# Hybrid layer: SSD scan, forget-gated attention, output projection, convolutional gated FFN

A Trainium2 kernel in Tile, and a series of changes to it. Each change is traced through the code, then its result is given.

The kernel takes 2048 prompt tokens and 128 sample tokens, as 17 tiles of 128, through projections, an SSD scan, attention with forget gates, an output projection and a gated feed-forward block. Weights and activations are split by `split` into a high and a low `F32R` part, and `mm3` sums three matmuls of such parts per `k` in PSUM. Intermediate results pass through DRAM tiles: `ssd_chunk` stores slices 0 to 3 of `mix_d`, the attention phases store slices 4 to 7, `out_proj` reads all eight and stores `h_d`, and `prep` reads `h_d`. Four names, `dma`, `dW`, `dS` and `dA`, stand for general loads, weight loads, stores and activation loads on the sync and scalar queues. Tile dependencies and the slots of each tag order the engines and the DMAs; the code writes no semaphore itself.

## The inputs

The reference program's inputs, by name, type and shape:

~~~text
x_prompt: float32 [1, 2048, 1024]
x_sample: float32 [8, 16, 1024]
cache_fox_k: float32 [1, 8, 512, 8, 64]
cache_fox_v: float32 [1, 8, 512, 8, 64]
cache_fox_logf: float32 [1, 8, 512, 8]
state_ssd: float32 [1, 8, 8, 64, 128]
state_ssd_conv: float32 [1, 8, 3, 1024]
state_ffn_conv: float32 [1, 8, 2, 5632]
norm1_g: float32 [1, 1024]
w_in: float32 [1, 1024, 3088]
ssd_conv_w: float32 [1, 4, 1024]
ssd_conv_b: float32 [1, 1024]
ssd_dt_bias: float32 [1, 8]
ssd_a_log: float32 [1, 8]
ssd_d: float32 [1, 8]
ssd_norm_g: float32 [1, 512]
fox_f_bias: float32 [1, 8]
w_out: float32 [1, 1024, 1024]
norm2_g: float32 [1, 1024]
w_up: float32 [1, 1024, 5632]
ffn_conv_w: float32 [1, 3, 5632]
ffn_conv_b: float32 [1, 5632]
w_down: float32 [1, 2816, 1024]
final_norm_g: float32 [1024]
~~~

## The kernel

This version passes the check below. Parts that the changes do not touch are left out, as marked.

~~~python
from contextlib import ExitStack
import concourse.bass as bass
import concourse.tile as tile
from concourse import mybir
from concourse.masks import make_identity
from concourse._compat import with_exitstack
F32 = mybir.dt.float32
F32R = mybir.dt.float32r
BF16 = mybir.dt.bfloat16
AF = mybir.ActivationFunctionType
ALU = mybir.AluOpType
AX = mybir.AxisListType
PSUM = bass.MemoryType.PSUM
DRAM = bass.MemoryType.DRAM
P = 128
D = 1024
KT = D // P
SEQ = 2048
NB = 8
NT = 16
PAST = 512
TOK = SEQ + NB * NT
NTILE = TOK // P
SMP = NTILE - 1
H = 8
HD = 64
FF = 2816
NFF = FF // P
EPS = 1e-6
NEG = -1.0e30
C_Z, C_X, C_DT, C_Q, C_K, C_V, C_F = 0, 512, 1536, 1544, 2056, 2568, 3080
PAD1 = 4
PAD2 = 2
NPART = 4
FPARTS = [
    [(0, 384, False), (384, 768, False)],
    [(768, 1152, False), (1152, 1536, False)],
    [(1536, 1920, False), (1920, 2048, True)],
]
GRP = 2
KB = 5
YB = 9
XB = 1
QB = 4
PB = 4
def win_width(w, pad, spad):
    return pad + (w[1] - w[0]) + ((spad + NT) * NB if w[2] else 0)
def win_tiles(w):
    return [c for c in range(w[0] // P, w[1] // P)] + ([SMP] if w[2] else [])
@with_exitstack
def hybrid_step(ctx: ExitStack, tc: tile.TileContext, i: dict, o: dict):
    nc = tc.nc
    V, S, G, T = nc.vector, nc.scalar, nc.gpsimd, nc.tensor
    dma = dW = dS = nc.sync.dma_start
    dA = nc.scalar.dma_start
    ctx.enter_context(nc.allow_non_contiguous_dma(reason="small layout moves"))
    dram = ctx.enter_context(tc.tile_pool(name="dram", bufs=1, space=DRAM))
    q1_d = dram.tile([H, 2, HD, SEQ], F32, name="q1_d")
    q2_d = dram.tile([H, 68, SEQ], F32, name="q2_d")
    k1_d = dram.tile([H, 2, HD, SEQ], F32, name="k1_d")
    k2_d = dram.tile([H, 68, SEQ], F32, name="k2_d")
    z_d = dram.tile([NTILE, P, 512], F32, name="z_d")
    xb_d = dram.tile([NTILE, P, 8, P], F32, name="xb_d")
    mix_d = dram.tile([NTILE, P, KT, P], F32, name="mix_d")
    h_d = dram.tile([NTILE, P, D], F32, name="h_d")
    ac_d = dram.tile([NTILE, H, P], F32, name="ac_d")
    st_d = dram.tile([H, 4, 3, 512], F32, name="st_d")
    sf_d = dram.tile([2, NB, H, PAST], F32, name="sf_d")
    kT_d = o["p_fox_kT"]
    const = ctx.enter_context(tc.tile_pool(name="const", bufs=1))
    ident = const.tile([P, P], F32, name="ident")
    make_identity(nc, ident)
    mhalf = const.tile([P, 4], F32, name="mhalf")
    V.memset(mhalf, -0.5)
    B = ExitStack()
    cb = B.enter_context(tc.tile_pool(name="cb", bufs=1, side="right"))
    ones = cb.tile([P, P], F32, name="ones")
    V.memset(ones, 1.0)
    tri = cb.tile([P, P], F32, name="tri")
    G.affine_select(tri, ones, pattern=[[1, P]], compare_op=ALU.is_ge, fill=0.0, base=0, channel_multiplier=-1)
    blkb = cb.tile([P, NB], F32, name="blkb")
    V.tensor_reduce(blkb, ident.rearrange("p (t b) -> p b t", b=NB), op=ALU.add, axis=AX.X)
    blk2 = cb.tile([P, NT, NB], F32, name="blk2")
    V.tensor_copy(blk2, blkb[:, None, :].to_broadcast([P, NT, NB]))
    blk2 = blk2.rearrange("p t b -> p (t b)")
    btri = cb.tile([P, P], F32, name="btri")
    G.affine_select(btri, blk2, pattern=[[1, P]], compare_op=ALU.is_ge, fill=0.0, base=0, channel_multiplier=-1)
    o3 = ones.rearrange("p (b t) -> p b t", t=NT)
    bh3 = cb.tile([P, 8, NT], F32, name="bh3")
    G.affine_select(bh3, o3, pattern=[[-NT, 8], [0, NT]], compare_op=ALU.is_ge, fill=0.0, base=0, channel_multiplier=1)
    G.affine_select(bh3, bh3, pattern=[[NT, 8], [0, NT]], compare_op=ALU.is_ge, fill=0.0, base=NT - 1, channel_multiplier=-1)
    identb = cb.tile([P, P], BF16, name="identb")
    V.tensor_copy(identb, ident)
    maskT = cb.tile([P, P], BF16, name="maskT")
    V.memset(maskT, 0.0)
    G.affine_select(maskT, maskT, pattern=[[-1, P]], compare_op=ALU.is_ge, fill=NEG, base=0, channel_multiplier=1)
    cw1 = cb.tile([P, 8, 5], F32, name="cw1")
    dma(cw1, i["cw1"])
    V.tensor_scalar_mul(cw1, cw1, 0.5)
    g1c = cb.tile([P, KT], F32, name="g1c")
    dma(g1c, i["g1c"])
    b16 = cb.tile([P, 16], F32, name="b16")
    dma(b16[:, 0:8], i["ssd_dt_bias"][0:1, :].to_broadcast([P, 8]))
    dma(b16[:, 8:16], i["fox_f_bias"][0:1, :].to_broadcast([P, 8]))
    abc = cb.tile([P, 8], F32, name="abc")
    dma(abc, i["ssd_a_log"][0:1, :].to_broadcast([P, 8]))
    S.activation(abc, abc, AF.Exp)
    V.tensor_scalar_mul(abc, abc, -1.0)
    dbc = cb.tile([P, 8], F32, name="dbc")
    dma(dbc, i["ssd_d"][0:1, :].to_broadcast([P, 8]))
    ngB = cb.tile([P, 512], F32, name="ngB")
    dma(ngB, i["ssd_norm_g"][0:1, :].to_broadcast([P, 512]))
    cs1 = cb.tile([P, 8, 27], F32, name="cs1")
    dt_t = cb.tile([P, NTILE, 8], F32, name="dt_t")
    acs = cb.tile([P, NTILE, 8], F32, name="acs")
    te = cb.tile([P, NTILE, 8], F32, name="te")
    ea = cb.tile([P, NTILE, 8], F32, name="ea")
    dec = cb.tile([P, 16, 8], F32, name="dec")
    decs = cb.tile([P, NB, 8], F32, name="decs")
    car = cb.tile([P, 8], F32, name="car")
    V.memset(car, 0.0)
    nfs = cb.tile([8, 2, P], F32, name="nfs")
    qTs = cb.tile([P, 4, P], F32, name="qTs")
    kTs = cb.tile([P, 4, P], F32, name="kTs")
    sst = cb.tile([P, 512], F32, name="sst")
    V.memset(sst, 0.0)
    def split(src, hi, lo, heng, leng):
        if heng is S:
            S.copy(hi, src)
        else:
            heng.tensor_copy(hi, src)
        leng.tensor_sub(lo, src, hi.bitcast(F32))
    def rsq(ss, n):
        G.tensor_scalar(ss, ss, 1.0 / n, EPS, op0=ALU.mult, op1=ALU.add)
        G.tensor_tensor(ss, ss, mhalf[:, 0:ss.shape[1]], op=ALU.pow)
    def mm3(ps, whi, wlo, wt, W, n):
        for k in range(n):
            T.matmul(ps[:, :W], whi(k), wt[:, 0, k, :W], start=k == 0, stop=False)
            T.matmul(ps[:, :W], whi(k), wt[:, 1, k, :W], start=False, stop=False)
            T.matmul(ps[:, :W], wlo(k), wt[:, 0, k, :W], start=False, stop=k == n - 1)
    def h3(ap):
        return ap.rearrange("p (h d) -> p h d", h=8)
    def b8(ap):
        return ap.unsqueeze(2).to_broadcast([P, 8, 64])
    A = ExitStack()
    bp = B.enter_context(tc.tile_pool(name="b", bufs=1, side="right"))
    psb = B.enter_context(tc.tile_pool(name="psb", bufs=1, space=PSUM, side="right"))
    ap_ = A.enter_context(tc.tile_pool(name="a", bufs=1, reuse_waits="tile"))
    psa = A.enter_context(tc.tile_pool(name="psa", bufs=1, space=PSUM, reuse_waits="tile"))
    def at(shape, tag, bufs, dt=F32):
        return ap_.tile(shape, dt, tag=tag, name=tag, bufs=bufs)
    def mmt():
        return psa.tile([P, 512], F32, tag="mm", name="mm", bufs=2)
    def tpt():
        return psa.tile([P, 512], F32, tag="tp", name="tp", bufs=1)
    def bt_(shape, tag, bufs, dt=F32):
        return bp.tile(shape, dt, tag=tag, name=tag, bufs=bufs)
    def pss():
        return psb.tile([P, 512], F32, tag="s", name="s", bufs=4)
    sc1 = cb.tile([P, 8, 3, NB], F32, name="sc1")
    s1 = at([P, 512], "xt", XB)[:, 0:192].rearrange("p (k t b) -> p k t b", k=8, b=NB)
    dma(s1, i["st1"])
    for t in range(3):
        for j in range(3 - t):
# ... lines 165 to 174 left out
    for row, v in ((q2_d[:, 64:66], 0), (q2_d[:, 66:68], 1), (k2_d[:, 66:68], 0)):
        for c in range(4):
            dma(row.rearrange("h r k -> r h k")[:, :, c * 512:(c + 1) * 512], cst[:, v:v + 1].to_broadcast([2, H, 512]))
    wins_of = {}
    def part_windows(p):
        t0 = p * 512
        return [(t0, t0 + 256, False), (t0 + 256, t0 + 512, p == 0)]
    def a_head(p, prev):
        res = []
        first = p == 0
        for e, w in enumerate(part_windows(p)):
            W = win_width(w, PAD1, 3)
# ... lines 187 to 198 left out
            for c0, n, col, xsrc in groups:
                N = n * P
                pr = tpt()
                if first:
                    xa = at([P, 2, KT, P], "cmw", 2).rearrange("p c k d -> p c (k d)")
                    dA(xa[:, 0:n], i["xr"][c0:c0 + n].rearrange("c p d -> p c d"))
                xTs = []
                for kk in range(0, KT, 4):
                    xT = at([P, 4, 256], "qk" if first else "xT", 2 if first else 1)
                    if first:
                        dma(xT[:, :, :N], xsrc[:, kk:kk + 4])
                    xTs.append(xT)
                for c in range(n):
# ... lines 212 to 214 left out
                    else:
                        for hf in range(2):
                            xt = at([P, 512], "xt", XB)
                            dA(xt, i["xr"][c0 + c][:, hf * 512:(hf + 1) * 512])
                            S.activation(xt, xt, AF.Square, accum_out=ss[:, hf:hf + 1])
                        V.tensor_add(ss[:, 0:1], ss[:, 0:1], ss[:, 1:2])
# ... lines 221 to 225 left out
                for kk in range(0, KT, 4):
                    xT = xTs[kk // 4]
                    if not first:
                        dma(xT[:, :, :N], xsrc[:, kk:kk + 4])
                    for k in range(4):
                        V.scalar_tensor_tensor(xT[:, k, :N], xT[:, k, :N], g1c[:, kk + k:kk + k + 1], pr[:, :N],
# ... lines 232 to 238 left out
    def gates(p, dtf):
# ... lines 240 to 265 left out
        V.tensor_copy(lf, ld[:, :, 8:16])
        dS(o["logf"][:, 4 * p:4 * p + 4], lf[:, 0:4])
        if p == 0:
            dS(o["logf"][:, SMP], lf[:, 4])
        pc = tpt()
        T.matmul(pc[:, 0:64], tri, ld[:, 0:4].rearrange("p c x -> p (c x)"), start=True, stop=True)
# ... lines 272 to 291 left out
        V.tensor_copy(ar[0:8 * n], pr[0:8 * n, 0:P])
        dS(ac_d[4 * p:4 * p + 4].rearrange("c h p -> (c h) p"), ar[0:32])
        if p == 0:
            dS(ac_d[SMP], ar[32:40])
        nf = at([P, 4, 8], "g_nf", 1)
        for c in range(4):
# ... lines 298 to 301 left out
        for a in range(2):
# ... lines 303 to 306 left out
            V.tensor_copy(fr, pr[0:8])
            dS(k2_d[:, 64 + a, p * 512:(p + 1) * 512], fr)
        if p > 0:
            return
# ... lines 311 to 315 left out
        clf = at([P, 512], "xT", 1)
        dma(clf[:, 0:256], i["clf"])
        pc = tpt()
        T.matmul(pc[:, 0:256], tri, clf[:, 0:256], start=True, stop=True)
# ... lines 320 to 335 left out
        for a in range(4):
            dS(sf_d[a // 2, 4 * (a % 2):4 * (a % 2) + 4].rearrange("b h (c p) -> (b h c) p", p=P), snr[:, a * P:(a + 1) * P])
        ow8 = at([P, 8, NB], "g_ow8", 1)
        V.tensor_mul(ow8, cto.rearrange("p b h -> p h b"), blkb[:, None, :].to_broadcast([P, 8, NB]))
# ... lines 340 to 348 left out
    def a_body(p):
        wins = wins_of[p]
        def proj_tm(src, n, use):
            wm = at([P, 2, KT, 272], "tmw", 1, F32R)
            for e in range(2):
                raw = at([P, 4, 272], "craw", 2)
                dW(raw[:, :, :n], src[:, 4 * e:4 * e + 4])
                split(raw[:, :, :n], wm[:, 0, 4 * e:4 * e + 4, :n], wm[:, 1, 4 * e:4 * e + 4, :n], S, G)
            for w, wt in wins:
# ... lines 358 to 366 left out
        def use_v(half):
            def f(ps, c):
                vt = at([P, 256], "ev", 3)
                S.copy(vt, ps[:, 0:256])
                dS(o["v"][c][:, half * 256:(half + 1) * 256], vt)
                if half == 1:
                    V.tensor_copy(dtf[:, 4 if c == SMP else c % 4], ps[:, 256:272])
            return f
        def use_z(half):
            def f(ps, c):
                th = at([P, 256], "ev", 3)
                S.activation(th, ps[:, 0:256], AF.Tanh, scale=0.5)
                zt = at([P, 256], "ev", 3)
                V.scalar_tensor_tensor(zt, th, 1.0, ps[:, 0:256], op0=ALU.add, op1=ALU.mult)
                dS(z_d[c][:, half * 256:(half + 1) * 256], zt)
            return f
        proj_tm(i["w_tm0"], 272, use_v(1))
        gates(p, dtf)
        proj_tm(i["w_tm"][0], 256, use_v(0))
        def load_cm(ct):
            raw = at([P, 4 * 272], "craw", 2)
            dW(raw[:, 0:D], i["w_cm"][ct])
            wc = at([P, 2, KT, P], "cmw", 2, F32R)
            split(raw[:, 0:D].rearrange("p (k c) -> p k c", c=P), wc[:, 0], wc[:, 1], S, G)
            return wc
        def proj_cm(ct, use):
            wc = load_cm(ct)
            for w, wt in wins:
                W = win_width(w, PAD1, 3)
                ps = mmt()
                mm3(ps, lambda k: wc[:, 0, k, :], lambda k: wc[:, 1, k, :], wt, W, KT)
                use(ps, w, W)
        def use_qk(kind, pair):
            sc = 0.125 if kind == 0 else 1.0
            sp = at([P, 2, 512], "qk", 2, F32R)
            def f(ps, w, W):
# ... lines 403 to 407 left out
                if kind:
                    kf = at([P, 256], "ev", 3)
                    S.copy(kf, src)
                    dS(kT_d[pair, :, w[0]:w[1]], kf)
                if w[2]:
                    S.activation((kTs if kind else qTs)[:, pair], ps[:, W - P:W], AF.Copy, scale=sc)
# ... lines 414 to 416 left out
                for e in range(2):
                    h = 2 * pair + e
                    hi, lo = (sp[e * 64:(e + 1) * 64, a].bitcast(F32) for a in range(2))
                    dS((k1_d if kind else q1_d)[h, 0, :, tt], hi)
                    dS((k1_d if kind else q1_d)[h, 1, :, tt], hi if kind else lo)
                    dS((k2_d if kind else q2_d)[h, 0:64, tt], lo if kind else hi)
            return f
        def use_x(ct):
            def f(ps, w, W):
                n = w[1] - w[0]
                ac = at([P, 384], "cac", 2)
                th = at([P, 384], "cth", 1)
                regs = [(1, 1, 0, n)]
                if w[2]:
                    regs.append((PAD1 + n, NB, n, P))
                off = n + (P if w[2] else 0)
                for a, st, of, cnt in regs:
                    av = ac[:, of:of + cnt]
                    S.activation(av, ps[:, a + 3 * st:a + 3 * st + cnt], AF.Identity, scale=cw1[:, ct, 3:4], bias=cw1[:, ct, 4:5])
                    for j in range(3):
                        V.scalar_tensor_tensor(av, ps[:, a + j * st:a + j * st + cnt], cw1[:, ct, j:j + 1], av,
                                               op0=ALU.mult, op1=ALU.add)
                    if of:
                        V.tensor_add(ac[:, of:of + 24], ac[:, of:of + 24], sc1[:, ct].rearrange("p t b -> p (t b)"))
                S.activation(th[:, :off], ac[:, :off], AF.Tanh)
                V.scalar_tensor_tensor(th[:, :off], th[:, :off], 1.0, ac[:, :off], op0=ALU.add, op1=ALU.mult)
                c0 = w[0] // P
                dS(xb_d[c0:c0 + 2, :, ct, :].rearrange("c p t -> p c t"), th[:, 0:256].rearrange("p (c t) -> p c t", t=P))
                if w[2]:
                    dS(xb_d[SMP, :, ct, :], th[:, 256:384])
                    V.tensor_copy(cs1[:, ct, 3:27], ps[:, W - 24:W])
                if w[1] == SEQ:
                    V.tensor_copy(cs1[:, ct, 0:3], ps[:, W - 3:W])
            return f
        for pair in range(4):
            proj_cm(pair, use_qk(0, pair))
            proj_cm(4 + pair, use_qk(1, pair))
        if p == 0:
            dS(o["s_fox_kT"].rearrange("j p t -> p j t"), kTs)
        for ct in range(8):
            proj_cm(8 + ct, use_x(ct))
        proj_tm(i["w_tm"][1], 256, use_z(0))
        proj_tm(i["w_tm"][2], 256, use_z(1))
        if p == NPART - 1:
            dS(o["conv1"], cs1)
    def ssd_chunk(c):
        smp = c == SMP
        xb = bt_([P, 8, P], "xb", 1)
        dma(xb, xb_d[c])
        zt = bt_([P, 512], "zt", 1)
        dma(zt, z_d[c])
        sg = bt_([P, 8, P], "sg", 1)
        dma(sg.rearrange("p h l -> p (h l)"), ac_d[c:c + 1].rearrange("c h p -> c (h p)").to_broadcast([P, D]))
        for h in range(8):
            V.tensor_scalar(sg[:, h], sg[:, h], acs[:, c, h:h + 1], 0.0, op0=ALU.subtract, op1=ALU.min)
        S.activation(sg, sg, AF.Exp)
        pb = pss()
        for g in range(2):
            T.transpose(pb[:, g * P:(g + 1) * P], xb[:, 4 + g], ident)
        for g in range(2):
            T.matmul(pb[:, 256 + g * P:256 + (g + 1) * P], xb[:, 4 + g], xb[:, 6 + g], start=True, stop=True)
        bs = bt_([P, 512], "bs", 1)
        bt, sc = bs[:, 0:256], bs[:, 256:512].rearrange("p (g l) -> p g l", g=2)
        S.copy(bt, pb[:, 0:256])
        V.tensor_mul(sc, pb[:, 256:512].rearrange("p (g l) -> p g l", g=2),
                     (btri if smp else tri)[:, None, :].to_broadcast([P, 2, P]))
        sg4 = sg.rearrange("p (g h) l -> p g h l", g=2)
        V.tensor_mul(sg4, sg4, sc.unsqueeze(2).to_broadcast([P, 2, 4, P]))
        px = pss()
        for k in range(4):
            T.transpose(px[:, k * P:(k + 1) * P], xb[:, k], ident)
        xd = bt_([P, 512], "xd", 1)
        V.tensor_mul(h3(xd), h3(px), b8(dt_t[:, c]))
        yt = bt_([P, 512], "yt", 1)
        V.tensor_mul(h3(yt), h3(px), b8(dbc))
        xe = bt_([P, 512], "xe", 1)
        G.tensor_mul(h3(xe), h3(xd), b8(te[:, c]))
        py = pss()
        for h in range(8):
            for hf in range(2):
                T.matmul(py[hf * 64:(hf + 1) * 64, h * 64:(h + 1) * 64], sg[:, h, hf * 64:(hf + 1) * 64],
                         xd[:, h * 64:(h + 1) * 64], start=True, stop=True)
        V.tensor_add(yt, yt, py)
        po = pss()
        if not smp:
            for g in range(2):
                T.matmul(po[:, g * 256:(g + 1) * 256], xb[:, 6 + g], sst[:, g * 256:(g + 1) * 256], start=True, stop=True)
            pn = pss()
            for g in range(2):
                T.matmul(pn[:, g * 256:(g + 1) * 256], bt[:, g * P:(g + 1) * P], xe[:, g * 256:(g + 1) * 256], start=True, stop=True)
            V.tensor_mul(h3(sst), h3(sst), b8(dec[:, c]))
            V.tensor_add(sst, sst, pn)
        else:
            for b in range(NB):
                s0 = bt_([P, 512], "yl", 2)
                dma(s0, i["s0T"][b])
                cm = bt_([P, 2, P], "cm", 1)
                V.memset(cm, 0.0)
                V.tensor_copy(cm.rearrange("p g (t b) -> p g t b", b=NB)[:, :, :, b],
                              xb[:, 6:8].rearrange("p g (t b) -> p g t b", b=NB)[:, :, :, b])
                for g in range(2):
                    T.matmul(po[:, g * 256:(g + 1) * 256], cm[:, g], s0[:, g * 256:(g + 1) * 256],
                             start=b == 0 and g == 0, stop=b == NB - 1 and g == 1, skip_group_check=True)
                xeb = bt_([P, 512], "pr", PB)
                V.tensor_scalar_mul(xeb, xe, blkb[:, b:b + 1])
                pn = pss()
                for g in range(2):
                    T.matmul(pn[:, g * 256:(g + 1) * 256], bt[:, g * P:(g + 1) * P], xeb[:, g * 256:(g + 1) * 256],
                             start=True, stop=True)
                V.tensor_mul(h3(s0), h3(s0), b8(decs[:, b]))
                V.tensor_add(s0, s0, pn)
                dS(o["s_ssdT"][b], s0)
        V.tensor_mul(h3(xd), h3(po), b8(ea[:, c]))
        V.tensor_add(yt, yt, xd)
        V.scalar_tensor_tensor(yt, yt, 0.5, zt, op0=ALU.mult, op1=ALU.mult)
        ss = bt_([P, 2], "ss", 2)
        for g in range(2):
            S.activation(xd[:, g * 256:(g + 1) * 256], yt[:, g * 256:(g + 1) * 256], AF.Square, accum_out=ss[:, g:g + 1])
        rsq(ss, 256)
        for g in range(2):
            gs = slice(g * 256, (g + 1) * 256)
            V.scalar_tensor_tensor(yt[:, gs], yt[:, gs], ss[:, g:g + 1], ngB[:, gs], op0=ALU.mult, op1=ALU.mult)
        pt = pss()
        for k in range(4):
            T.transpose(pt[:, k * P:(k + 1) * P], yt[:, k * P:(k + 1) * P], ident)
        S.copy(zt, pt)
        dS(mix_d[c, :, 0:4, :], zt.rearrange("p (k t) -> p k t", t=P))
        if c == SMP - 1:
            dS(o["p_ssdT"], sst)
    k3_pool = []
    def load_k(h, kb, extra=False):
        if extra and k3_pool:
            k12 = k3_pool[0].tile([P, 2, 528], F32R, tag="k12", name="k12", bufs=4)
        else:
            k12 = bt_([P, 2, 528], "k12", KB, F32R)
        cc = slice(kb * 512, (kb + 1) * 512)
        dma(k12[:, 0, 0:512].bitcast(F32), k1_d[h].rearrange("a d k -> (a d) k")[:, cc])
        dma(k12[0:68, 1, 0:512].bitcast(F32), k2_d[h, :, cc])
        return k12
    def load_v(pair, kb):
        vr = bt_([P, 4, P], "v", 2)
        dma(vr, o["v"][4 * kb:4 * kb + 4, :, pair * P:(pair + 1) * P].rearrange("c p d -> p c d"))
        return vr
    def load_q(h, qb):
        q12 = bt_([P, 2, 512], "q12", QB, F32R)
        cc = slice(qb * 512, (qb + 1) * 512)
        dma(q12[:, 0].bitcast(F32), q1_d[h].rearrange("a d k -> (a d) k")[:, cc])
        dma(q12[0:68, 1].bitcast(F32), q2_d[h, :, cc])
        return q12
    def s_phase(h, qb, done):
        q12 = load_q(h, qb)
        nm = bt_([P, 4, 4], "nm", 2)
        dn = bt_([P, 4, 4], "dn", 2)
        for kb in range(qb + 1):
            k12 = load_k(h, kb)
            for qi in range(4):
                W = (qi + 1) * P if kb == qb else 512
                ps = pss()
                qs = slice(qi * P, (qi + 1) * P)
                T.matmul(ps[:, :W], q12[:, 0, qs], k12[:, 0, :W], start=True, stop=False)
                T.matmul(ps[:, :W], q12[0:68, 1, qs], k12[0:68, 1, :W], start=False, stop=kb != qb)
                if kb == qb:
                    T.matmul(ps[:, W - P:W], identb, maskT, start=False, stop=True)
                V.tensor_reduce(nm[:, qi, kb:kb + 1], ps[:, :W], op=ALU.max, axis=AX.X, negate=True)
                S.activation(ps[:, :W], ps[:, :W], AF.Exp, bias=nm[:, qi, kb:kb + 1], accum_out=dn[:, qi, kb:kb + 1])
                yield
        nb = qb + 1
        rd = bt_([P, 3, 4], "rd", 2)
        M = bt_([P, 4], "M", 2)
        if nb > 1:
            V.tensor_reduce(M, nm[:, :, :nb], op=ALU.min, axis=AX.X)
            V.tensor_sub(nm[:, :, :nb], nm[:, :, :nb], M.unsqueeze(2).to_broadcast([P, 4, nb]))
            S.activation(nm[:, :, :nb], nm[:, :, :nb], AF.Exp, scale=-1.0)
            V.tensor_mul(dn[:, :, :nb], dn[:, :, :nb], nm[:, :, :nb])
            V.tensor_reduce(rd[:, 2], dn[:, :, :nb], op=ALU.add, axis=AX.X)
        else:
            V.tensor_copy(M, nm[:, :, 0])
            V.tensor_copy(rd[:, 2], dn[:, :, 0])
        V.reciprocal(rd[:, 2], rd[:, 2])
        mh = bt_([P, 2, 4], "mh", 2, F32R)
        split(M, mh[:, 0], mh[:, 1], V, V)
        V.tensor_copy(rd[:, 0:2], mh.bitcast(F32))
        pt = pss()
        T.transpose(pt[0:12, 0:128], rd.rearrange("p a c -> p (a c)"), ident)
        rr = bt_([12, P], "rr", 2)
        V.tensor_copy(rr, pt[0:12, 0:128])
        dS(st_d[h, qb].rearrange("a (c p) -> (a c) p", p=P), rr)
        dma(q12[66:68, 1].bitcast(F32), st_d[h, qb, 0:2])
        if h % 2 == 0:
            rdb_of[0] = bt_([P, 512], "rdb", 2)
        rdb = rdb_of[0]
        dma(rdb[(h % 2) * 64:(h % 2 + 1) * 64], st_d[h, qb, 2:3].to_broadcast([64, 512]))
        done.append((q12, rdb))
    rdb_of = [None]
    def t_phase(pair, qb, qq, rdb):
        pv = psb.tile([P, 512], F32, tag="pv", name="pv", bufs=1)
        order = [qb] + list(range(qb))
        late = None
        def weigh(vr, jj, of, prs, first, last):
            for e in range(2):
                T.matmul(pv[e * 64:(e + 1) * 64, of:512], vr[:, jj, e * 64:(e + 1) * 64], prs[e][:, :512 - of],
                         start=first, stop=last)
        for kb in order:
            kk = [load_k(2 * pair + e, kb, True) for e in range(2)]
            vr = load_v(pair, kb)
            for jj in range(4):
                of = jj * P if kb == qb else 0
                W = 512 - of
# ... lines 625 to 637 left out
                late = (vr, jj, of, prs, kb == qb and jj == 0, kb == order[-1] and jj == 3)
                yield
        weigh(*late)
        yl = bt_([P, 512], "yl", 2)
        V.tensor_mul(yl, pv, rdb)
        dS(mix_d[4 * qb:4 * qb + 4, :, 4 + pair, :].rearrange("c p t -> p c t"), yl.rearrange("p (c t) -> p c t", t=P))
    def mix_part(p):
        def scores(pair, done):
            for e in range(2):
                yield from s_phase(2 * pair + e, p, done)
        cur = []
        for _ in scores(0, cur):
# ... lines 650 to 660 left out
    def sample_attention():
# ... lines 662 to 676 left out
        HW = (PAST + NT) // 2
# ... lines 678 to 686 left out
        for b in range(NB):
            for a in range(2):
                dma(nfb[32 * a:32 * a + 8, 0:PAST].bitcast(F32), sf_d[a, b])
                V.tensor_copy(nfb[32 * a:32 * a + 8, PAST:], nfs[:, a].rearrange("p (t b) -> p b t", b=NB)[:, b])
            kT, vc = [], []
            for a in range(2):
                kt = bt_([P, 2, PAST + NT], "k12", KB)
                dma(kt[:, :, 0:PAST], i["ckT"][b, 2 * a:2 * a + 2].rearrange("j p k -> p j k"))
                V.tensor_copy(kt[:, :, PAST:], kTs.rearrange("p j (t b) -> p j b t", b=NB)[:, 2 * a:2 * a + 2, b])
                kT += [kt[:, 0], kt[:, 1]]
            vn = bt_([NT, 512], "yl", 2)
            dma(vn, o["v"][SMP].rearrange("(t b) d -> b t d", b=NB)[b])
            for a in range(2):
                vt = bt_([P, 2, 528], "k12", KB)
                dma(vt[:, :, 0:512], i["cv"][b, a * 256:(a + 1) * 256].rearrange("(c p) d -> p c d", p=P))
                vc += [vt[:, 0], vt[:, 1]]
            ps = [pss(), pss()]
# ... lines 704 to 741 left out
        for h in range(H):
            dS(mix_d[SMP, (h % 2) * 64:(h % 2 + 1) * 64, 4 + h // 2, :], ys[:, h])
    def out_weights():
        wo = []
        for k in range(KT):
            raw = op.tile([P, D], F32, tag="raw", name="raw", bufs=2)
            dW(raw, i["w_out"][0, k * P:(k + 1) * P, :])
            w = op.tile([P, 2, D], F32R, tag="wo", name="wo", bufs=KT)
            split(raw, w[:, 0], w[:, 1], S, G)
            wo.append(w)
        return wo
    def out_proj(c):
        mr = op.tile([P, KT, P], F32, tag="raw", name="raw", bufs=2)
        dA(mr, mix_d[c])
        mx = op.tile([P, 2, KT, P], F32R, tag="mx", name="mx", bufs=2)
        split(mr, mx[:, 0], mx[:, 1], S, V)
        y = op.tile([P, D], F32, tag="y", name="y", bufs=1)
        dA(y, i["xr"][c])
        for e in range(2):
            cc = slice(e * 512, (e + 1) * 512)
            ps = pso.tile([P, 512], F32, tag="dn", name="dn")
# ... lines 763 to 766 left out
            V.tensor_add(y[:, cc], y[:, cc], ps)
        dS(h_d[c], y)
    def rms2(xt, gB, dst):
        ss = tp.tile([P, 1], F32, tag="ss", name="ss")
        S.activation(dst, xt, AF.Square, accum_out=ss)
        rsq(ss, D)
        V.scalar_tensor_tensor(dst, xt, ss, gB, op0=ALU.mult, op1=ALU.mult)
    ys_ = {}
    nwin = []
    def prep(w):
        W = win_width(w, PAD2, 2)
        wt = nTp.tile([P, 2, KT, W], F32R, tag="nT", name="nT")
# ... lines 779 to 787 left out
        for c in win_tiles(w):
            col = PAD2 + c * P - w[0] if c != SMP else sb + 2 * NB
            y = yp.tile([P, D], F32, tag="y", name="y")
            dA(y, h_d[c])
            ys_[c] = y
            nt = tp.tile([P, D], F32, tag="nt", name="nt")
            rms2(y, g2B, nt)
            for kk in range(2):
                ptt = pst.tile([P, 4, P], F32, tag="tp", name="tp")
# ... lines 797 to 800 left out
    def load_w(src):
        raw = rp.tile([P, D], F32, tag="raw", name="raw")
        dW(raw, src)
        wr = bp3.tile([P, 2, D], F32R, tag="w", name="wr")
        split(raw, wr[:, 0], wr[:, 1], S, G)
        return wr
    def up(f, wg, ht, base, w, wt):
        W = win_width(w, PAD2, 2)
# ... lines 809 to 811 left out
        for e in range(2):
            ct = f + e * NFF
            ps = psm.tile([P, 512], F32, tag="mm", name="mm")
# ... lines 815 to 819 left out
            ac = tp.tile([P, 512], F32, tag=f"ac{e}", name="ac")
# ... lines 821 to 836 left out
    def down(g, tiles):
        for n, c in enumerate(tiles):
            for e in range(2):
                cc = slice(e * 512, (e + 1) * 512)
                ps = psd.tile([P, 512], F32, tag="dn", name="dn")
                ts_ = slice(n * P, (n + 1) * P)
                for x, (ht, wd) in enumerate(g):
                    T.matmul(ps, ht[:, 0, ts_], wd[:, 0, cc], start=x == 0, stop=False)
                    T.matmul(ps, ht[:, 0, ts_], wd[:, 1, cc], start=False, stop=False)
                    T.matmul(ps, ht[:, 1, ts_], wd[:, 0, cc], start=False, stop=x == len(g) - 1)
                V.tensor_add(ys_[c][:, cc], ys_[c][:, cc], ps)
    def finish(c):
        nt = tp.tile([P, D], F32, tag="nt", name="nt")
        rms2(ys_.pop(c), gfB, nt)
        dS(o["y"][c], nt)
    def ffn_part(x):
        part = FPARTS[x]
# ... lines 854 to 856 left out
        for f0 in range(0, NFF, GRP):
            fs = range(f0, f0 + GRP)
            hts, wgs = {}, {}
            def begin(f):
                hts[f] = bp3.tile([P, 2, len(tiles) * P], F32R, tag="w", name="wr")
                wgs[f] = [load_w(i["w_up"][f + e * NFF]) for e in range(2)]
            def one_up(f, k):
                up(f, wgs[f], hts[f], k * len(win_tiles(part[0])) * P, *wins[k])
# ... lines 865 to 882 left out
        if last:
            dS(o["conv2"], cs2)
        for c in tiles:
            finish(c)
# ... lines 887 to 900 left out
    O = ExitStack()
    op = O.enter_context(tc.tile_pool(name="op", bufs=1, reuse_waits="tile"))
    pso = O.enter_context(tc.tile_pool(name="pso", bufs=3, space=PSUM, reuse_waits="tile"))
    k3 = ExitStack()
    k3_pool.append(k3.enter_context(tc.tile_pool(name="k3", bufs=1, reuse_waits="tile")))
# ... lines 906 to 911 left out
    F = ExitStack()
    one = F.enter_context(tc.tile_pool(name="o3", bufs=1, side="right", reuse_waits="tile"))
    nTp = F.enter_context(tc.tile_pool(name="nT2", bufs=2, side="right", reuse_waits="tile"))
    yp = F.enter_context(tc.tile_pool(name="y3", bufs=YB, side="right", reuse_waits="tile"))
    tp = F.enter_context(tc.tile_pool(name="t3", bufs=2, side="right", reuse_waits="tile"))
    psm = F.enter_context(tc.tile_pool(name="psm3", bufs=3, space=PSUM, side="right", reuse_waits="tile"))
    pst = F.enter_context(tc.tile_pool(name="pst3", bufs=2, space=PSUM, side="right", reuse_waits="tile"))
    g2B = one.tile([P, D], F32, name="g2B")
    dA(g2B, i["norm2_g"][0:1, :].to_broadcast([P, D]))
    for w in FPARTS[0]:
        prep(w)
    for c in range(12, 16):
        out_proj(c)
    gfB = one.tile([P, D], F32, name="gfB")
    dA(gfB, i["final_norm_g"].rearrange("(a d) -> a d", a=1).to_broadcast([P, D]))
    cw2 = one.tile([P, 2 * NFF, 4], F32, name="cw2")
    dA(cw2, i["cw2"])
    s2 = tp.tile([P, 2 * NFF, 2, NB], F32, tag="nt", name="s2")
    dA(s2, i["st2"])
    sc2 = one.tile([P, 2 * NFF, 2, NB], F32, name="sc2")
    tm2 = tp.tile([P, 2 * NFF, NB], F32, tag="ac0", name="tm2")
# ... lines 933 to 937 left out
    cs2 = one.tile([P, 2 * NFF, 18], F32, name="cs2")
    O.close()
    rp = F.enter_context(tc.tile_pool(name="r3", bufs=3, reuse_waits="tile"))
    bp3 = F.enter_context(tc.tile_pool(name="b3", bufs=9, reuse_waits="tile"))
    psd = F.enter_context(tc.tile_pool(name="psd3", bufs=3, space=PSUM, reuse_waits="tile"))
# ... lines 943 to 948 left out
    def tiles_cm(w):
        n = w.shape[1] // P
        return w.reshape(KT, P, n, P).transpose(2, 1, 0, 3)
    def tiles_tm(w):
        return w.reshape(KT, P, w.shape[1]).transpose(1, 0, 2)
# ... lines 954 to 977 left out
_OUTS = [("y", (NTILE, P, D)), ("v", (NTILE, P, 512)), ("p_fox_kT", (4, P, SEQ)), ("s_fox_kT", (4, P, P)),
# ... lines 979 to 981 left out
    def sample(a):
        return a.reshape(NT, NB, *a.shape[1:]).swapaxes(0, 1)
# ... lines 984 to 998 left out
def kernel(**inputs):
# ... lines 1000 to 1005 left out
    for name, a in _lay_in(inputs).items():
        arrays[f"in_{name}"] = a
        ins[name] = nc.dram_tensor(f"in_{name}", a.shape, _mybir.dt.from_np(a.dtype), kind="ExternalInput").ap()
    for name, shape in _OUTS:
        outs[name] = nc.dram_tensor(f"out_{name}", shape, _mybir.dt.float32, kind="ExternalOutput").ap()
# ... lines 1011 to 1015 left out
~~~

## The check

Each version is built for the chip and then run in the instruction-level simulator with its race detector on. The run must end, and the outputs must be finite and agree with the reference within bounds. A version can fail by a data race (a PSUM bank conflict among them), a semaphore race, a deadlock, NaN or inf, wrong values, a read of memory that it has not written, or a refusal by the build. The simulator fills memory that was never written with NaN and refuses most reads of bytes that still belong to an earlier tile. Tile gives a tile its slot at its first write; tiles of one tag take their slots in the order in which the code first writes them, while other ready work may be reordered; a deadlock over slots is found when the kernel is built.

## Change 1, to the kernel above

~~~diff
--- before.py
+++ after.py
@@ -39,6 +39,7 @@
 ]
 GRP = 2
 KB = 5
+DQ = "sass"
 YB = 9
 XB = 1
 QB = 4
@@ -51,8 +52,7 @@
 def hybrid_step(ctx: ExitStack, tc: tile.TileContext, i: dict, o: dict):
     nc = tc.nc
     V, S, G, T = nc.vector, nc.scalar, nc.gpsimd, nc.tensor
-    dma = dW = dS = nc.sync.dma_start
-    dA = nc.scalar.dma_start
+    dma, dW, dS, dA = ({"s": nc.sync, "a": nc.scalar, "g": nc.gpsimd}[x].dma_start for x in DQ)
     ctx.enter_context(nc.allow_non_contiguous_dma(reason="small layout moves"))
     dram = ctx.enter_context(tc.tile_pool(name="dram", bufs=1, space=DRAM))
     q1_d = dram.tile([H, 2, HD, SEQ], F32, name="q1_d")
~~~

The change adds a string `DQ = "sass"` and binds `dma`, `dW`, `dS` and `dA` from it, so that weight loads issue from the scalar queue and `dA` loads from the sync queue. Two things are to be checked: whether each `dW` into `craw` or `raw` can get its slot given the `S.copy` in `split` on the same queue, and whether `dA` reads of `mix_d` and `h_d` follow their stores.

`DQ` is read letter by letter, so `dW` becomes the scalar queue and `dma`, `dS` and `dA` the sync queue. `proj_tm` and `load_cm` load into `craw` with two slots, `out_weights` into `raw` with two, `load_w` into `raw` with three. Each load is its tile's first write, and `split` then reads the tile twice: `S.copy(hi, src)`, and a subtraction on `G` that needs that copy's `hi`. The third `craw` load waits for the first load's copy and subtraction, and a `raw` load waits likewise for the earlier tile of its slot. The copy stands ahead of it on the scalar queue, and the subtraction needs nothing issued behind it, so no circle forms.

`mix_d` and `h_d` are tiles of pool `dram`; their dependencies follow the order of accesses in the code, which the diff keeps. Loads and stores now share sync, and the Trainium skill's page "DMA: Bandwidth & Descriptors" says a shared queue does not order a read after a write, while the full completion count does. `dA(mr, mix_d[c])` and `dA(y, h_d[c])` wait for that count. `mr`, `y` and both sources are `F32`, so no cast is asked of sync.

Verdict: it passes the check.

Result: the version passed the check.

## Change 2, to the kernel above

~~~diff
--- before.py
+++ after.py
@@ -496,6 +496,7 @@
             for hf in range(2):
                 T.matmul(py[hf * 64:(hf + 1) * 64, h * 64:(h + 1) * 64], sg[:, h, hf * 64:(hf + 1) * 64],
                          xd[:, h * 64:(h + 1) * 64], start=True, stop=True)
+        yield
         V.tensor_add(yt, yt, py)
         po = pss()
         if not smp:
@@ -508,6 +509,7 @@
             V.tensor_add(sst, sst, pn)
         else:
             for b in range(NB):
+                yield
                 s0 = bt_([P, 512], "yl", 2)
                 dma(s0, i["s0T"][b])
                 cm = bt_([P, 2, P], "cm", 1)
@@ -526,6 +528,7 @@
                 V.tensor_mul(h3(s0), h3(s0), b8(decs[:, b]))
                 V.tensor_add(s0, s0, pn)
                 dS(o["s_ssdT"][b], s0)
+        yield
         V.tensor_mul(h3(xd), h3(po), b8(ea[:, c]))
         V.tensor_add(yt, yt, xd)
         V.scalar_tensor_tensor(yt, yt, 0.5, zt, op0=ALU.mult, op1=ALU.mult)
~~~

The change puts three `yield` statements into `ssd_chunk`: before `py` is added to `yt`, at the top of the sample loop over `b`, and before `po` is read. Two things are to be checked: whether every caller of `ssd_chunk` runs its body to the end, and whether `py`, `po` and other callers' `pss()` tiles fit the four slots of tag `s` in first-write order.

A `yield` in a function makes a call return a generator, whose body starts only when something iterates it. The diff edits `ssd_chunk` and no caller. In the kernel above `ssd_chunk` has neither `yield` nor `return`, so a call runs the body and gives `None`. A caller that iterated `None` would raise a TypeError, and that kernel passes the check. Its callers therefore do not iterate the value, and now each call builds a generator that is never advanced.

The second place falls away: `pb`, `px`, `py`, `po`, `pn` and `pt` are never made, so `ssd_chunk` takes none of the four `s` slots.

What is lost is `dS(mix_d[c, :, 0:4, :], ...)`. It fills slices 0 to 3; `t_phase` fills `4 + pair` and `sample_attention` fills `4 + h // 2`, which are slices 4 to 7. `out_proj` still issues `dA(mr, mix_d[c])` over all `KT` = 8 slices, so half of what it reads was never written and is NaN. `o["s_ssdT"]` and `o["p_ssdT"]` stay unwritten too, but outputs are compared only after the run, so this read is met first.

Verdict: it produces NaN or inf.

Result: the version produced NaN or inf.

~~~text
NonfiniteError: mix_d_63 has 65536 nan elements, 50%
~~~

## Change 3, on top of change 1

~~~diff
--- before.py
+++ after.py
@@ -39,7 +39,7 @@
 ]
 GRP = 2
 KB = 5
-DQ = "sass"
+DQ = "sasa"
 YB = 9
 XB = 1
 QB = 4
@@ -59,6 +59,7 @@
     q2_d = dram.tile([H, 68, SEQ], F32, name="q2_d")
     k1_d = dram.tile([H, 2, HD, SEQ], F32, name="k1_d")
     k2_d = dram.tile([H, 68, SEQ], F32, name="k2_d")
+    qs_d = dram.tile([4, P, P], F32, name="qs_d")
     z_d = dram.tile([NTILE, P, 512], F32, name="z_d")
     xb_d = dram.tile([NTILE, P, 8, P], F32, name="xb_d")
     mix_d = dram.tile([NTILE, P, KT, P], F32, name="mix_d")
~~~

The change sets `DQ` to `"sasa"`, which moves the `dA` loads from the sync queue to the scalar queue beside `dW`, and declares a DRAM tile `qs_d`. Two things are to be checked: whether the build accepts `qs_d` in pool `dram` with the accesses the code makes to it, and whether `dA` loads on the scalar queue can get their slots and follow the stores to `mix_d` and `h_d`.

`qs_d` is 4 × 128 × 128 `F32`, which is 256 KiB of DRAM. The version it starts from binds no such name, so any line of `hybrid_step` that ran and used it would have stopped that build with a NameError. The tile thus has no access. It takes no slot, and its tag, its own name, is shared with no other tile. No NaN can be read from it.

The fourth letter makes `dA` the scalar queue, where the kernel above has it beside the `S.copy` of each weight `split`; new beside it are the `dW` loads, each ahead of its own copy. In `a_head`, `xt` has one slot: `dA(xt, ...)` for the second half waits for `S.activation(xt, xt, AF.Square, ...)` of the first, which stands ahead of it on that queue. In `out_proj`, `y` has one slot, freed by `dS(h_d[c], y)` on sync; that store needs additions and matmuls fed by the same tile's `split(mr, ...)`, whose scalar copy is also ahead.

`mix_d` and `h_d` are tracked tiles, so the scalar sequencer holds each dependent `dA` for the stores' full completion count. `S.copy(zt, pt)`, which feeds a store to `mix_d`, precedes that load by the same dependency.

Verdict: it passes the check.

Result: the version passed the check.
